# A change to a kernel

A Trainium2 kernel in raw Bass. Each change is traced through the code before it is run; then its result is given, and at the end why.

## The inputs

From the reference program:

~~~python
D_MODEL = 1024
BATCH = 1
SEQ = 256
DEPTH = 1
GRID_W = 64
EPS = 1e-6
GLA_HEADS = 4
GLA_DK = 64
GLA_DV = 128
GLA_RANK = 16
GLA_NORMALIZER = 16.0
GLA_CHUNK = 64
ATT_HEADS = 8
ATT_KV_HEADS = 2
ATT_DH = 64
Q_BLOCK = 128
ROPE_THETA = 10000.0
N_EXPERTS = 32
TOP_K = 4
D_FF = D_MODEL
SWIGLU_ALPHA = 1.702
SWIGLU_LIMIT = 7.0
EXPERT_BLOCK = 256
GLA_QK = GLA_HEADS * GLA_DK
GLA_V = GLA_HEADS * GLA_DV
ATT_Q = ATT_HEADS * ATT_DH
ATT_KV = ATT_KV_HEADS * ATT_DH
D_MIX = GLA_V + ATT_Q
IN_SPLITS = (GLA_QK, GLA_QK, GLA_V, GLA_V, GLA_RANK, GLA_RANK, ATT_Q, ATT_KV, ATT_KV)
D_IN = GLA_QK * 2 + GLA_V * 2 + GLA_RANK * 2 + ATT_Q + ATT_KV * 2
kernel_name = "hybrid_gla_axialgqa_moe_encoder"
_drawn_inputs = setup_inputs
def setup_inputs(seed: int = 0) -> dict:
    key = jax.random.key(seed)
    ks = jax.random.split(key, 20)
    f32 = jnp.float32
    L = DEPTH
    def nrm(k, shape, scale):
        return jax.random.normal(k, shape, f32) * scale
    def gain(k, shape):
        return 1.0 + 0.05 * jax.random.normal(k, shape, f32)
    return {
        "x": nrm(ks[0], (BATCH, SEQ, D_MODEL), 1.0),
        "mix_norm_g": gain(ks[1], (L, D_MODEL)),
        "w_in": nrm(ks[2], (L, D_MODEL, D_IN), D_MODEL ** -0.5),
        "w_gate_f": nrm(ks[3], (L, GLA_RANK, GLA_QK), GLA_RANK ** -0.5),
        "b_gate_f": nrm(ks[4], (L, GLA_QK), 0.1),
        "w_gate_b": nrm(ks[5], (L, GLA_RANK, GLA_QK), GLA_RANK ** -0.5),
        "b_gate_b": nrm(ks[6], (L, GLA_QK), 0.1),
        "gla_head_g": gain(ks[7], (L, GLA_DV)),
        "q_norm_g": gain(ks[8], (L, ATT_DH)),
        "k_norm_g": gain(ks[9], (L, ATT_DH)),
        "w_out": nrm(ks[10], (L, D_MIX, D_MODEL), D_MIX ** -0.5),
        "ffn_norm_g": gain(ks[11], (L, D_MODEL)),
        "w_router": nrm(ks[12], (L, D_MODEL, N_EXPERTS), D_MODEL ** -0.5),
        "b_router": nrm(ks[13], (L, N_EXPERTS), 0.01),
        "w1": nrm(ks[14], (L, N_EXPERTS, D_MODEL, 2 * D_FF), D_MODEL ** -0.5),
        "b1": nrm(ks[15], (L, N_EXPERTS, 2 * D_FF), 0.02),
        "w2": nrm(ks[16], (L, N_EXPERTS, D_FF, D_MODEL), D_FF ** -0.5),
        "b2": nrm(ks[17], (L, N_EXPERTS, D_MODEL), 0.02),
        "final_norm_g": gain(ks[18], (D_MODEL,)),
    }
def setup_inputs(seed=0):
    import zlib
    import numpy as np
    out = dict(_drawn_inputs(seed))
    spreads = {}
    factors = {'q_norm_g': 4.03, 'k_norm_g': 3.393, 'b1': 5.42, 'b2': 6.244}
    for name, (base, spread) in spreads.items():
        noise = np.random.default_rng([zlib.crc32(name.encode()), seed]).standard_normal(out[name].shape)
        drawn = base * np.exp(spread * noise) if base else spread * noise
        out[name] = __import__('jax').numpy.asarray(drawn.astype(out[name].dtype))
    for name, factor in factors.items():
        out[name] = (out[name] * factor).astype(out[name].dtype)
    return out
~~~

## The kernel

This version passes the check below. Parts that the changes do not touch are left out, as marked.

~~~python
from contextlib import ExitStack
import numpy as np
import concourse.bass as bass
from concourse import mybir
F32 = mybir.dt.float32
I32 = mybir.dt.int32
U32 = mybir.dt.uint32
BF16 = mybir.dt.bfloat16
ALU = mybir.AluOpType
ACT = mybir.ActivationFunctionType
AX = mybir.AxisListType
P = 128
SEQ = 256
TILES = SEQ // P
D = 1024
KD = D // P
# ... lines 17 to 21 left out
HEADS, KV_HEADS, DH = 8, 2, 64
ROPE_THETA = 10000.0
EXPERTS, TOP_K, FF = 32, 4, 1024
# ... lines 25 to 35 left out
CAP = 64
GROUPS = P // CAP
ROUNDS = SEQ // CAP
FG = FF // GROUPS
SUB = FG // P
SLOTS = 16
SLOT = 2048
B1_ROWS = (32, 64)
FIN_G_ROW = 96
# ... lines 45 to 50 left out
UNROLL = 4
# ... lines 52 to 57 left out
def shape_constants():
    p = np.arange(P)
    ident = np.eye(P)
    iota = np.tile(np.arange(CAP), (P, GROUPS))
    before = (p[:, None] < p[None, :]) * 1.0
    ones = np.ones((P, P))
# ... lines 64 to 76 left out
def encoder_layer(nc, x, w_in, w_out, w_router, w1, b1, w2, b2, gate_w, columns, rows, final_g,
                  c_keep, c_front, later, split, out):
    ctx = ExitStack()
    with ctx:
# ... lines 81 to 86 left out
        tok = sb("tok", [P, TILES, D])
        ckeep = sb("ckeep", [P, 4 * P])
        ident, iota, before, ones = (ckeep[:, i * P:(i + 1) * P] for i in range(4))
        biases = sb("biases", [P, D])
        b2_sb = biases[0:EXPERTS, :]
        b1_sb = [biases[r:r + GROUPS, :] for r in B1_ROWS]
        split_sb = sb("split_sb", [P, P])
        wr_sb = sb("wr_sb", [P, KD, EXPERTS])
# ... lines 95 to 97 left out
        stat = sb("stat", [P, 144])
        extra = sb("extra", [1, 4], I32)
        fin_g = biases[FIN_G_ROW:FIN_G_ROW + 1, :]
# ... lines 101 to 157 left out
        logit = back(TILES, EXPERTS)
# ... lines 159 to 161 left out
        chosen = back(TILES, EXPERTS)
# ... lines 163 to 169 left out
        gatedT = back(TILES, P)
        xg = back(KD * CAP)
        assert back.at <= KD * SEQ
        reuse = Carve(work, at_gatedT)
        hit = reuse(TILES, TOP_K * EXPERTS)
        back = Carve(work, KD * SEQ + EARLY * SLOT)
        at_glu = back.at
        glu = back(FG)
        lin = back(FG)
        sig = back(FG)
        hidT = back(SUB, P)
        part0 = back(TILES * D // 2).bitcast(BF16).rearrange("p (t d) -> p t d", d=D)
        gateT = back(SEQ)
        res = back(D // GROUPS)
        reuse = Carve(work, at_glu)
        left = reuse(TILES, D)
        assert back.at <= WORK
        parts12 = tok.bitcast(BF16).rearrange("p t (i d) -> p t i d", i=PARTS - 1)
        parts = [[part0[:, t, :]] + [parts12[:, t, i, :] for i in range(PARTS - 1)] for t in range(TILES)]
        bank = [ctx.enter_context(nc.psum_tensor(f"bank{i}", [P, 512], F32))[:, :] for i in range(8)]
        names = """x0_in x1_in ident_in col_in const_in w_out_att_in w_out_gla_in fin_g_in fin_g_ps stored
# ... lines 191 to 193 left out
            gv_sb gr_sig swish_ps sg_done qkT_ps qkT_sb
            score_ps nmax_done prob_done prob_normed probT_ps probT_a probT_v attT_ps attT_sb att_used
            backward_ps mix_ps mix_a mix_done ogla_ps ogla_sq ogla_var ogla_rstd ogla_sb
            glaT_ps glaT_v glaT_a h_ps h_done hsq var2 rstd2 hT_ps hT_v hT_a
            n2_done part0 left1 part1 part2
# ... lines 199 to 205 stand in the diff
        slot_in = [sem(f"slot_in{s}") for s in range(SLOTS)]
        early_in = [sem(f"early_in{s}") for s in range(EARLY)]
        b1_in = [sem(f"b1_in{i}") for i in range(2)]
        Y = (0, 1, 3, 4)
        block = ctx.enter_context(nc.Block())
# ... lines 211 to 214 left out
        def by_half(chunk):
            return chunk.rearrange("p (j n) -> p j n", n=D)
        @block.sync
        def _(sp):
            sp.dma_start(h[:, 0, :], x[0:P, :]).then_inc(S.x0_in, 16)
            sp.dma_start(ckeep, c_keep).then_inc(S.ident_in, 16)
            sp.dma_start(h[:, 1, :], x[P:SEQ, :]).then_inc(S.x1_in, 16)
            sp.dma_start(col, columns).then_inc(S.col_in, 16)
            for k in range(KD):
                sp.dma_start(w_in_sb[:, k, :], w_in[k * P:(k + 1) * P, :]).then_inc(win_in[k], 16)
                if k == 2:
                    sp.dma_start(cfront, c_front).then_inc(S.const_in, 16)
                    sp.dma_start(row, rows).then_inc(S.const_in, 16)
                    sp.dma_start(wg[0:2 * RANK, :], gate_w).then_inc(S.const_in, 16)
            sp.dma_start(later_sb, later).then_inc(S.const_in, 16)
            sp.dma_start(wr_sb, w_router.rearrange("p (k e) -> p k e", e=EXPERTS)).then_inc(S.const_in, 16)
            for r in B1_ROWS:
# ... lines 232 to 237 stand in the diff
                    .then_inc(S.w_out_att_in, 16)
            sp.dma_start(w_out_gla, w_out[0:GLA_V, :].rearrange("(k p) n -> p k n", p=P)).then_inc(S.w_out_gla_in, 16)
            def load(to, loaded, e, r):
                if r < W1_CHUNKS:
                    sp.dma_start(to, w1[e, r * P:(r + 1) * P, :]).then_inc(loaded, 16)
# ... lines 243 to 251 stand in the diff
                load(early[i], early_in[i], (SLOTS + i) // PER_EXPERT, (SLOTS + i) % PER_EXPERT)
            for s in range(9):
                sp.wait_ge(S.pass3, min(KD, ((s + 1) * SLOT - 1) // D_IN + 1))
                first_ring(s)
            sp.wait_ge(S.kk_done, 1)
            load_early(0)
            sp.wait_ge(S.mix_ps, 2)
            for s in range(9, 12):
                first_ring(s)
            sp.wait_ge(S.attT_ps, ATT_PAIRS)
            for i in range(1, EARLY):
                load_early(i)
            sp.wait_ge(S.att_used, 1)
            for s in range(12, 14):
                first_ring(s)
# ... lines 267 to 274 stand in the diff
                c = SLOTS + used
                q, r = divmod(c, PER_EXPERT)
                if r == 0:
                    sp.wait_ge(S.chunk_used, it * PER_BODY + ((q - 2) * PER_EXPERT + W1_CHUNKS))
                    load_b1(q, e)
                sp.wait_ge(S.chunk_used, it * PER_BODY + (used + 1))
                load(slot(slot_of(c)), slot_in[slot_of(c)], e, r)
            for c in range(FIRST, FIRST + SLOTS):
                q, r = divmod(c, PER_EXPERT)
                sp.wait_ge(S.chunk_used, c - FIRST + 1)
                if r == 0:
                    sp.wait_ge(S.chunk_used, (q - 2) * PER_EXPERT + W1_CHUNKS)
                    load_b1(q, q)
                load(slot(slot_of(c)), slot_in[slot_of(c)], q, r)
            bodies = EXPERTS // UNROLL
            with sp.Fori(0, rounds * bodies + (bodies - 1)) as it:
                for used in range(FIRST, FIRST + PER_BODY):
                    refill(it, used, (it * UNROLL + (SLOTS + used) // PER_EXPERT) % EXPERTS)
            last = rounds * bodies + (bodies - 1)
            for used in range(FIRST, PER_BODY - SLOTS):
                refill(last, used, EXPERTS - UNROLL + (SLOTS + used) // PER_EXPERT)
# ... lines 296 to 302 stand in the diff
        def _(pool):
            minus_half = stat[:, 64:96]
            pool.memset(minus_half, -0.5).then_inc(S.pool_step, 1)
            pool.wait_ge(S.pool_step, 1)
            def rsqrt(to, of, n):
# ... lines 308 to 313 left out
            pool.tensor_tensor(wr_sb, wr_sb, ffn_g.rearrange("p (k o) -> p k o", o=1).broadcast_to([P, KD, EXPERTS]), ALU.mult)\
# ... lines 315 to 319 left out
            pool.tensor_tensor(sg8, sg8, head_g.rearrange("p (o d) -> p o d", o=1).broadcast_to([P, TILES * GLA_HEADS, DV]),
                               ALU.mult).then_inc(S.sg_done, 1)
            pool.wait_ge(S.ogla_var, 1)
            rsqrt(stat[:, 56:64], stat[:, 48:56], 8).then_inc(S.ogla_rstd, 1)
            for t in range(TILES):
                pool.wait_ge(S.var2, t + 1)
                rsqrt(stat[:, 4 + t:5 + t], stat[:, 2 + t:3 + t], 1).then_inc(S.rstd2, 1)
                if t == 0:
                    pool.wait_ge(S.n2_done, 1)
                    pool.wait_ge(S.part0, 1)
                    pool.tensor_tensor(left[:, 0, :], tok[:, 0, :], parts[0][0], ALU.subtract).then_inc(S.left1, 1)
            for t in range(TILES):
                pool.wait_ge(S.part1, t + 1)
                pool.tensor_tensor(parts[t][2], left[:, t, :], parts[t][1], ALU.subtract).then_inc(S.part2, 1)
            for t in range(TILES):
                pool.wait_ge(S.var3, t + 1)
                rsqrt(stat[:, 4 + t:5 + t], stat[:, 2 + t:3 + t], 1).then_inc(S.rstd3, 1)
        @block.scalar
        def _(act):
            act.wait_ge(S.x0_in, 16)
            nc.scalar.activation(rot.rearrange("p a b -> p (a b)")[:, 0:D], h[:, 0, :], ACT.Square,
                                 accum_out=stat[:, 0:1]).then_inc(S.sq_done, 1)
            act.wait_ge(S.col_in, 16)
            for k in (2, 3, 6, 7):
                act.wait_ge(S.xT_ps, k // 2 + 1)
                nc.scalar.activation(turned[:, k, :], bank[7][:, (k % 2) * SEQ:(k % 2 + 1) * SEQ], ACT.Copy,
                                     scale=mix_g[:, k:k + 1]).then_inc(S.xT_a, 1)
            act.wait_ge(S.rms_ps, 1)
            nc.scalar.activation(rms, bank[6][:, 0:SEQ], ACT.Copy).then_inc(S.rms_sb, 1)
            act.wait_ge(S.rstd_done, TILES)
            act.wait_ge(S.pass1, 1)
            for t in range(TILES):
                inv = stat[:, 4 + t:5 + t]
                nc.scalar.activation(raw[:, t, 0:ATT_Q].rearrange("p (b k d) -> p k b d", k=KV_HEADS, d=DH),
                                     bank[3 + t][:, :].rearrange("p (k b d) -> p k b d", k=KV_HEADS, d=DH), ACT.Copy,
                                     scale=inv).then_inc(S.raw_sb, 1)
            for t in range(TILES):
                inv = stat[:, 4 + t:5 + t]
                nc.scalar.activation(raw[:, t, ATT_Q:QK], bank[5][:, t * SEQ:t * SEQ + ATT_KV], ACT.Copy,
                                     scale=inv).then_inc(S.raw_sb, 1)
                nc.scalar.activation(av[:, t, :], bank[5][:, t * SEQ + ATT_KV:(t + 1) * SEQ], ACT.Copy,
                                     scale=inv).then_inc(S.raw_sb, 1)
# ... lines 362 to 364 left out
            nc.scalar.activation(gA, gA, ACT.Exp, scale=-1.0).then_inc(S.gabs, 1)
# ... lines 366 to 368 left out
            nc.scalar.activation(rot, raw, ACT.Square).then_inc(S.raw_sq, 1)
            act.wait_ge(S.arg_done, 1)
            nc.scalar.activation(gX, gA, ACT.Exp, scale=1.0 / GLA_NORMALIZER).then_inc(S.exp_done, 1)
            act.wait_ge(S.exp_done, 1)
            nc.scalar.activation(gA, gA, ACT.Exp, scale=-1.0 / GLA_NORMALIZER).then_inc(S.exp_done, 1)
            act.wait_ge(S.arg_done, 2)
            nc.scalar.activation(gB, gB, ACT.Exp, scale=1.0 / GLA_NORMALIZER).then_inc(S.exp_done, 1)
            nc.scalar.activation(gM, gM, ACT.Exp, scale=1.0 / GLA_NORMALIZER).then_inc(S.exp_done, 1)
            act.wait_ge(S.pass2, KD)
            for t in range(TILES):
                nc.scalar.activation(gv[:, t, :], bank[6 + t][:, :], ACT.Copy, scale=stat[:, 4 + t:5 + t]).then_inc(S.gv_sb, 1)
            act.wait_ge(S.pass3, KD)
            for t in range(TILES):
                nc.scalar.activation(sg[:, t, :], bank[3 + t][:, :], ACT.Sigmoid, scale=stat[:, 4 + t:5 + t]).then_inc(S.gr_sig, 1)
            def weights_out(i):
# ... lines 384 to 386 left out
                nc.scalar.activation(probT[:, 0, :], bank[6][:, :], ACT.Copy).then_inc(S.probT_a, 1)
            def gla_scores(pair):
                act.wait_ge(S.mix_ps, pair + 1)
                nc.scalar.activation(mix[2 * pair], bank[3][:, :], ACT.Copy).then_inc(S.mix_a, 1)
# ... lines 391 to 406 left out
            for j in range(2):
                act.wait_ge(S.attT_ps, 2 * j + 2)
                nc.scalar.activation(turned[:, 4 + 2 * j:6 + 2 * j, :], bank[j][:, :].rearrange("p (b t) -> p b t", t=SEQ),
                                     ACT.Copy).then_inc(S.attT_sb, 1)
            act.wait_ge(S.ogla_ps, 1)
            for t in range(TILES):
                nc.scalar.activation(tok[:, t, 0:GLA_V], bank[3 + t][:, :], ACT.Square).then_inc(S.ogla_sq, 1)
            act.wait_ge(S.glaT_ps, 2)
            nc.scalar.activation(turned[:, 0:4, P:SEQ], bank[2][:, :].rearrange("p (k t) -> p k t", t=P),
                                 ACT.Copy).then_inc(S.glaT_a, 1)
            for t in range(TILES):
                act.wait_ge(S.h_done, 2 * t + 2)
                nc.scalar.activation(left[:, t, :], h[:, t, :], ACT.Square, accum_out=stat[:, t:t + 1]).then_inc(S.hsq, 1)
                if t == 0:
                    act.wait_ge(S.rstd2, 1)
                    nc.scalar.activation(parts[0][0], h[:, 0, :], ACT.Copy, scale=stat[:, 4:5]).then_inc(S.part0, 1)
            for t in range(TILES):
                act.wait_ge(S.hT_ps, 2 * t + 2)
                nc.scalar.activation(turned[:, 4:8, t * P:(t + 1) * P], bank[(2, 7)[t]][:, :].rearrange("p (k t) -> p k t", t=P),
                                     ACT.Copy).then_inc(S.hT_a, 1)
            act.wait_ge(S.rstd2, 2)
            nc.scalar.activation(parts[1][0], h[:, 1, :], ACT.Copy, scale=stat[:, 5:6]).then_inc(S.part0, 1)
            for t in range(TILES):
                act.wait_ge(S.left1, t + 1)
                nc.scalar.activation(parts[t][1], left[:, t, :], ACT.Copy).then_inc(S.part1, 1)
            act.wait_ge(S.top_done, 1)
            for t in range(TILES):
                nc.scalar.activation(weight[:, t, :], logit[:, t, :], ACT.Exp, bias=stat[:, 6 + t:7 + t])\
                    .then_inc(S.wexp_done, 1)
            def expert(n):
# ... lines 437 to 443 stand in the diff
                    .then_inc(S.gatedT_sb, 1)
                act.wait_ge(S.chunk_used, (n + 1) * PER_EXPERT)
                nc.scalar.activation(res, bank[2][:, :], ACT.Copy).then_inc(S.res_ready, 1)
            for n in range(UNROLL):
                expert(n)
            bodies = EXPERTS // UNROLL
            act.wait_ge(S.extra_done, 1)
            rounds = act.value_load(extra[0:1, 0:1], min_val=0, max_val=ROUNDS - 1)
            with act.Fori(1, rounds * bodies + bodies) as it:
# ... lines 453 to 461 stand in the diff
            def step(ins):
                steps[0] += 1
                ins.then_inc(S.dve_step, 1)
                dve.wait_ge(S.dve_step, steps[0])
            def mean_eps(out_, in_, n):
                return nc.vector.tensor_scalar(out_, in_, 1.0 / n, EPS, ALU.mult, ALU.add)
            dve.wait_ge(S.x1_in, 16)
            step(nc.vector.scalar_tensor_tensor(swp.rearrange("p a b -> p (a b)")[:, 0:D], h[:, 1, :], 1.0, h[:, 1, :],
                                                ALU.mult, ALU.mult, accum_out=stat[:, 1:2]))
            dve.wait_ge(S.sq_done, 1)
            for t in range(TILES):
                mean_eps(stat[:, 2 + t:3 + t], stat[:, t:t + 1], D).then_inc(S.var_done, 1)
            dve.wait_ge(S.col_in, 16)
            for k in (0, 1, 4, 5):
                dve.wait_ge(S.xT_ps, k // 2 + 1)
                nc.vector.tensor_scalar(turned[:, k, :], bank[6][:, (k % 2) * SEQ:(k % 2 + 1) * SEQ], mix_g[:, k:k + 1], None,
                                        ALU.mult).then_inc(S.xT_v, 1)
            dve.wait_ge(S.rstd_done, TILES)
            dve.wait_ge(S.ident_in, 16)
            for t in range(TILES):
                last = nc.vector.tensor_scalar(diag[:, t * P:(t + 1) * P], ident, stat[:, 4 + t:5 + t], None, ALU.mult)
            last.then_inc(S.diag_done, 1)
            dve.wait_ge(S.const_in, 16 * 8)
            for i, g in enumerate((q_g, k_g)):
                scale = DH ** -0.5 if i == 0 else 1.0
                for t in range(TILES):
                    nc.vector.scalar_tensor_tensor(tab[:, i, 0, t * DH:(t + 1) * DH], cos[:, t, :], scale, g,
                                                   ALU.mult, ALU.mult)
# ... lines 490 to 498 left out
            nc.vector.tensor_tensor(zg[0:2 * RANK, :], bank[2][0:2 * RANK, 0:SEQ], rms[0:2 * RANK, :], ALU.mult).then_inc(S.zg_sb, 1)
            rms2 = rms.rearrange("p (o t) -> p o t", o=1).broadcast_to([P, 2, SEQ])
            for i, scale in enumerate((DK ** -0.5, 1.0)):
                nc.vector.scalar_tensor_tensor(gqk[:, i, :].rearrange("p (g t) -> p g t", g=2),
                                               bank[i][:, :].rearrange("p (g t) -> p g t", g=2), scale, rms2,
                                               ALU.mult, ALU.mult).then_inc(S.gqk_sb, 1)
# ... lines 505 to 532 left out
            mean_eps(stat[:, 8:28], stat[:, 28:48], DH).then_inc(S.hvar_done, 1)
# ... lines 534 to 548 left out
            nc.vector.tensor_tensor(rot.rearrange("p t (h d) -> p (t h) d", d=DH), rot.rearrange("p t (h d) -> p (t h) d", d=DH),
                                    stat[:, 28:48].rearrange("p (h o) -> p h o", o=1).broadcast_to([P, TILES * NH, DH]),
                                    ALU.mult).then_inc(S.rope_done, 1)
# ... lines 552 to 556 left out
            for d in range(2):
                nc.vector.tensor_tensor(pairs(gX, d), pairs(gX, d), q2, ALU.mult).then_inc(S.gla_ready, 1)
                nc.vector.tensor_tensor(pairs(gA, d), pairs(gA, d), k2, ALU.mult).then_inc(S.gla_ready, 1)
# ... lines 560 to 564 left out
            for d in range(2):
                nc.vector.tensor_tensor(pairs(gB, d), pairs(gB, d), q2, ALU.mult).then_inc(S.gla_ready, 1)
# ... lines 567 to 587 left out
            def row_maxima(i):
# ... lines 589 to 594 left out
                nc.vector.tensor_scalar(nm, nm, -1.0, None, ALU.mult).then_inc(S.nmax_done, 1)
# ... lines 596 to 624 left out
            for t in range(TILES):
                nc.vector.scalar_tensor_tensor(sg[:, t, :], bank[3 + t][:, :], stat[:, 4 + t:5 + t], sg[:, t, :],
                                               ALU.mult, ALU.mult).then_inc(S.swish_ps, 1)
# ... lines 628 to 641 left out
            mean_eps(stat[:, 48:56], stat[:, 56:64], DV).then_inc(S.ogla_var, 1)
            dve.wait_ge(S.ogla_rstd, 1)
            dve.wait_ge(S.sg_done, 1)
            for t in range(TILES):
                last = nc.vector.tensor_tensor(g8[:, t, :, :], bank[3 + t][:, :].rearrange("p (h d) -> p h d", d=DV),
                                               stat[:, 56 + 4 * t:60 + 4 * t].rearrange("p (h o) -> p h o", o=1)
                                               .broadcast_to([P, GLA_HEADS, DV]), ALU.mult)
            step(last)
            for t in range(TILES):
                nc.vector.tensor_tensor(tok[:, t, 0:GLA_V], tok[:, t, 0:GLA_V], sg[:, t, :], ALU.mult)\
# ... lines 652 to 654 left out
            for t in range(TILES):
                dve.wait_ge(S.h_ps, t + 1)
                for nb in range(2):
                    nc.vector.tensor_tensor(h[:, t, nb * 512:(nb + 1) * 512], bank[Y[2 * t + nb]][:, :],
                                            h[:, t, nb * 512:(nb + 1) * 512], ALU.add).then_inc(S.h_done, 1)
                dve.wait_ge(S.hsq, t + 1)
                mean_eps(stat[:, 2 + t:3 + t], stat[:, t:t + 1], D).then_inc(S.var2, 1)
                if t == 0:
                    dve.wait_ge(S.rstd2, 1)
                    nc.vector.tensor_scalar(tok[:, 0, :], h[:, 0, :], stat[:, 4:5], None, ALU.mult).then_inc(S.n2_done, 1)
# ... lines 665 to 668 left out
            dve.wait_ge(S.rstd2, 2)
            step(nc.vector.tensor_scalar(tok[:, 1, :], h[:, 1, :], stat[:, 5:6], None, ALU.mult))
            dve.wait_ge(S.part0, 2)
            dve.wait_ge(S.left1, 1)
            nc.vector.tensor_tensor(left[:, 1, :], tok[:, 1, :], parts[1][0], ALU.subtract).then_inc(S.left1, 1)
# ... lines 674 to 680 stand in the diff
                last = nc.vector.max(top[:, t, :], logit[:, t, :])
            step(last)
            for t in range(TILES):
                last = nc.vector.tensor_scalar(stat[:, 6 + t:7 + t], top[:, t, 0:1], -1.0, None, ALU.mult)
            last.then_inc(S.top_done, 1)
            topu = topi.bitcast(U32).rearrange("p (t k) -> p t k", k=8)
            for t in range(TILES):
                last = nc.vector.max_index(topu[:, t, :], top[:, t, :], logit[:, t, :])
            step(last)
            step(nc.vector.tensor_copy(topf, topu))
# ... lines 691 to 693 left out
                                               topf[:, t, 0:TOP_K].rearrange("p (k o) -> p k o", o=1).broadcast_to([P, TOP_K, EXPERTS]),
                                               ALU.is_equal)
            step(last)
            for t in range(TILES):
                last = nc.vector.tensor_reduce(chosen[:, t, :], hit[:, t, :].rearrange("p (k e) -> p e k", e=EXPERTS), AX.X, ALU.add)
# ... lines 699 to 705 stand in the diff
                dve.wait_ge(S.wexp_done, TILES)
                step(nc.vector.tensor_tensor(weight, weight, chosen, ALU.mult))
                step(nc.vector.tensor_reduce(stat[:, 8:10], weight, AX.X, ALU.add))
                step(nc.vector.reciprocal(stat[:, 10:12], stat[:, 8:10]))
                step(nc.vector.memset(gate_t, 0.0))
                for t in range(TILES):
                    for r in range(ROUNDS):
                        last = nc.vector.tensor_scalar(gate_t[:, t, r * EXPERTS:(r + 1) * EXPERTS], weight[:, t, :],
                                                       stat[:, 10 + t:11 + t], None, ALU.mult)
                last.then_inc(S.tables_done, 1)
                for r in range(1, ROUNDS):
# ... lines 717 to 723 stand in the diff
                step(nc.vector.tensor_reduce(stat[0:1, 16:17], stat[0:1, 13:12 + ROUNDS], AX.X, ALU.add))
                nc.vector.tensor_copy(extra[0:1, 0:1], stat[0:1, 16:17]).then_inc(S.extra_done, 1)
                dve.wait_ge(S.tables_done, 1)
            def gather_mask(n):
                for t in range(TILES):
                    last = nc.vector.tensor_scalar(onehot[:, t, :], iota[:, 0:CAP], rank_t[:, t, bass.ds(n, 1)], None,
                                                   ALU.is_equal)
                last.then_inc(S.onehot_ready, 1)
            def gathered_out(n):
                dve.wait_ge(S.gathered, n + 1)
                nc.vector.tensor_tensor(xg.rearrange("p (k c) -> p k c", c=CAP), bank[6][:, :].rearrange("p (k c) -> p k c", c=CAP),
                                        ffn_g.rearrange("p (k o) -> p k o", o=1).broadcast_to([P, KD, CAP]), ALU.mult)\
                    .then_inc(S.xg_ready, 1)
            def expert(n):
                dve.wait_ge(S.gatedT_ps, n)
                for t in range(TILES):
                    last = nc.vector.tensor_scalar(gated[:, t, :], iota, rank_t[:, t, bass.ds(n, 1)],
                                                   gate_t[:, t, bass.ds(n, 1)], ALU.is_equal, ALU.mult)
                last.then_inc(S.gated_ready, 1)
                dve.wait_ge(S.gathered, n + 1)
                gather_mask(n + 1)
                dve.wait_ge(S.chunk_used, n * PER_EXPERT + W1_CHUNKS)
                nc.vector.tensor_scalar(glu, bank[2][:, :], LIMIT, None, ALU.min).then_inc(S.glu_ready, 1)
                nc.vector.tensor_scalar(lin, bank[5][:, :], LIMIT, -LIMIT, ALU.min, ALU.max).then_inc(S.dve_step, 1)
                dve.wait_ge(S.dve_step, n * 2 + (base + 1))
                nc.vector.scalar_tensor_tensor(lin, lin, 1.0, glu, ALU.add, ALU.mult).then_inc(S.dve_step, 1)
                dve.wait_ge(S.dve_step, n * 2 + (base + 2))
                dve.wait_ge(S.sig_ready, n + 1)
                nc.vector.tensor_tensor(lin, lin, sig, ALU.mult).then_inc(S.hid_ready, 1)
                gathered_out(n + 1)
# ... lines 754 to 757 left out
            nc.vector.tensor_copy(gateT[0:EXPERTS, :], bank[7][0:EXPERTS, 0:SEQ]).then_inc(S.gateT_sb, 1)
            base = steps[0]
            for n in range(UNROLL):
                expert(n)
            bodies = EXPERTS // UNROLL
            dve.wait_ge(S.extra_done, 1)
            rounds = dve.value_load(extra[0:1, 0:1], min_val=0, max_val=ROUNDS - 1)
            with dve.Fori(1, rounds * bodies + bodies) as it:
                for q in range(UNROLL):
                    expert(it * UNROLL + q)
# ... lines 768 to 786 stand in the diff
            pe.wait_ge(S.ident_in, 16)
            pe.wait_ge(S.x0_in, 16)
            pe.wait_ge(S.x1_in, 16)
            for pair in range(KD // 2):
                if pair >= 2:
                    pe.wait_ge(S.xT_v if pair == 2 else S.xT_a, 2)
                for k in (2 * pair, 2 * pair + 1):
                    for t in range(TILES):
                        o = (k % 2) * SEQ + t * P
                        last = nc.tensor.transpose(bank[6 + pair % 2][:, o:o + P], h[:, t, k * P:(k + 1) * P], ident)
                last.then_inc(S.xT_ps, 1)
            def xT(k, t=None):
                return turned[:, k, :] if t is None else turned[:, k, t * P:(t + 1) * P]
            for k in range(KD):
                pe.wait_ge(win_in[k], 16)
                pe.wait_ge((S.xT_v, S.xT_a)[k // 2 % 2], 2 * (k // 4) + k % 2 + 1)
                a, z = k == 0, k == KD - 1
                def put(o, l, r, first):
                    return mm(o, l, r, start=a and first, stop=z, skip_group_check=True)
                w = w_in_sb[:, k, :]
                put(bank[2][0:2 * RANK, 0:SEQ], w[:, C_ZG:C_AQ], xT(k), True)
                for i, c0 in enumerate((C_GQ, C_GK)):
                    for pair in range(2):
                        put(bank[i][:, pair * SEQ:(pair + 1) * SEQ], w[:, c0 + pair * P:c0 + (pair + 1) * P], xT(k), pair == 0)
                for t in range(TILES):
                    put(bank[3 + t][:, :], xT(k, t), w[:, C_AQ:C_AK], True)
                    last = put(bank[5][:, t * SEQ:(t + 1) * SEQ], xT(k, t), w[:, C_AK:D_IN], t == 0)
# ... lines 814 to 946 left out
            def turn_heads(k0, done):
                for t, b in enumerate((5, 2)):
                    for k in range(4):
                        last = nc.tensor.transpose(bank[b][:, k * P:(k + 1) * P], tok[:, t, (k0 + k) * P:(k0 + k + 1) * P], ident)
# ... lines 951 to 953 left out
            for t in range(TILES):
                if t == 1:
                    pe.wait_ge(S.ogla_sb, TILES)
                for k in range(4):
                    for nb in range(2):
                        last = mm(bank[Y[2 * t + nb]][:, :], xT(4 + k, t), w_out_att[:, k, nb * 512:(nb + 1) * 512],
                                  start=k == 0, stop=False, skip_group_check=True)
# ... lines 961 to 964 left out
            for t in range(TILES):
                pe.wait_ge((S.glaT_v, S.glaT_a)[t], 1)
                for k in range(4):
                    for nb in range(2):
                        last = mm(bank[Y[2 * t + nb]][:, :], xT(k, t), w_out_gla[:, k, nb * 512:(nb + 1) * 512],
                                  start=False, stop=k == 3, skip_group_check=True)
                last.then_inc(S.h_ps, 1)
            pe.wait_ge(S.wr_done, 1)
            for t in range(TILES):
                for half, b in enumerate(((5, 2), (6, 7))[t]):
                    pe.wait_ge(S.h_done, 2 * t + half + 1)
                    for k in range(4):
                        kb = half * 4 + k
                        last = nc.tensor.transpose(bank[b][:, k * P:(k + 1) * P], h[:, t, kb * P:(kb + 1) * P], ident)
                    last.then_inc(S.hT_ps, 1)
            for t in range(TILES):
# ... lines 981 to 1005 stand in the diff
                for k in range(KD):
                    for i in range(PARTS):
                        for t in range(TILES):
# ... lines 1009 to 1021 stand in the diff
                if first and c < SLOTS:
                    pe.wait_ge(slot_in[c], 16)
                    return slot(c)
                if first and c < FIRST:
                    pe.wait_ge(early_in[c - SLOTS], 16)
# ... lines 1027 to 1039 stand in the diff
                    for j in range(GROUPS):
                        for g in range(2):
                            last = mm(bank[(2, 5)[g]][j * CAP:(j + 1) * CAP, :], xg[:, k * CAP:(k + 1) * CAP],
# ... lines 1043 to 1065 stand in the diff
                        for j in range(GROUPS):
                            last = mm(bank[2][j * CAP:(j + 1) * CAP, :], hidT[:, s, half * CAP:(half + 1) * CAP],
                                      chunk[:, half, j * 512:(j + 1) * 512], start=s == 0 and half == 0,
                                      stop=s == SUB - 1 and half == GROUPS - 1, skip_group_check=True)
                    last.then_inc(S.chunk_used, 1)
# ... lines 1071 to 1078 stand in the diff
            with pe.Fori(1, rounds * bodies + bodies) as it:
# ... lines 1080 to 1093 stand in the diff
    from concourse.bass_utils import run_bass_kernel_spmd
    def by_partition(v):
        return np.asarray(v).reshape(-1, P).T
    gate_w = np.zeros((2 * RANK, 2 * GLA_QK), np.float32)
    gate_w[0:RANK, 0:GLA_QK] = np.asarray(w_gate_f)[0]
# ... lines 1099 to 1103 left out
    arrays = {
# ... lines 1105 to 1107 left out
        "w_router": np.asarray(w_router)[0].reshape(KD, P, EXPERTS).transpose(1, 0, 2).reshape(P, KD * EXPERTS),
        "w1": np.asarray(w1)[0],
        "b1": np.asarray(b1)[0],
# ... lines 1111 to 1119 left out
        "split": (i[None, :] // CAP == np.arange(GROUPS)[:, None]).astype(np.float32),
# ... lines 1121 to 1131 left out
~~~

## The check

Each version is built for the chip and then run in the instruction-level simulator with its race detector on. The run must end, and the outputs must be finite and agree with the reference within bounds. A version can fail by a data race, a semaphore race, a deadlock, NaN or inf, wrong values, a read of memory that it has not written, or a refusal by the build. The simulator fills memory that was never written with NaN and refuses most reads of bytes that still belong to an earlier tile.

## Change 1, to the kernel above

~~~diff
--- before.py
+++ after.py
@@ -199,7 +199,7 @@
             logit_ps top_done wexp_done chosen_done rank_ps count_ps tables_done gateT_ps gateT_sb extra_done
             onehot_ready gathered xg_ready glu_ready sig_ready hid_ready combined
             gated_ready gatedT_ps gatedT_sb hidT_ps hidT_sb res_ready chunk_used
-            y_done ysq var3 rstd3 fin_done
+            y_done y_gained ysq ysum var3 rstd3 fin_a fin_v
             act_step dve_step pool_step""".split()
         S = type("Semaphores", (), {n: sem(n) for n in names})
         win_in = [sem(f"win_in{k}") for k in range(KD)]
@@ -232,6 +232,11 @@
                 sp.dma_start(split_sb[r:r + GROUPS, :], split).then_inc(S.const_in, 16)
             sp.dma_start(b2_sb, b2).then_inc(S.const_in, 16)
             sp.dma_start(fin_g, final_g).then_inc(S.fin_g_in, 16)
+            def load_b1(n, e):
+                sp.dma_start(b1_sb[n % 2].rearrange("j (g f) -> j g f", g=2),
+                             b1[e].rearrange("(g j f) -> j g f", g=2, j=GROUPS)).then_inc(b1_in[n % 2], 16)
+            load_b1(0, 0)
+            load_b1(1, 1)
             for kv in range(KV_HEADS):
                 sp.dma_start(w_out_att[kv * DH:(kv + 1) * DH, :, :],
                              w_out[GLA_V + kv * 4 * DH:GLA_V + (kv + 1) * 4 * DH, :].rearrange("(b p) n -> p b n", p=DH))\
@@ -243,9 +248,6 @@
                 else:
                     s = r - W1_CHUNKS
                     sp.dma_start(by_half(to), w2[e].rearrange("(j s p) n -> s p j n", j=GROUPS, p=P)[s]).then_inc(loaded, 16)
-            def load_b1(n, e):
-                sp.dma_start(b1_sb[n % 2].rearrange("j (g f) -> j g f", g=2),
-                             b1[e].rearrange("(g j f) -> j g f", g=2, j=GROUPS)).then_inc(b1_in[n % 2], 16)
             def first_ring(s):
                 load(slot(s), slot_in[s], s // PER_EXPERT, s % PER_EXPERT)
             def load_early(i):
@@ -267,8 +269,6 @@
             sp.wait_ge(S.h_ps, TILES)
             for s in range(14, SLOTS):
                 first_ring(s)
-            load_b1(0, 0)
-            load_b1(1, 1)
             sp.wait_ge(S.extra_done, 1)
             rounds = sp.value_load(extra[0:1, 0:1], min_val=0, max_val=ROUNDS - 1)
             def refill(it, used, e):
@@ -296,7 +296,7 @@
             for t in range(TILES):
                 for nb in range(2):
                     cols = slice(nb * 512, (nb + 1) * 512)
-                    sp.wait_ge(S.fin_done, 2 * t + nb + 1)
+                    sp.wait_ge((S.fin_a, S.fin_v)[nb], t + 1)
                     sp.dma_start(out[t * P:(t + 1) * P, cols], tok[:, t, cols]).then_inc(S.stored, 16)
             sp.wait_ge(S.stored, 16 * 2 * TILES)
         @block.gpsimd
@@ -437,7 +437,7 @@
                 act.wait_ge(S.glu_ready, n + 1)
                 nc.scalar.activation(sig, glu, ACT.Sigmoid, scale=ALPHA).then_inc(S.sig_ready, 1)
                 act.wait_ge(S.hidT_ps, n + 1)
-                nc.scalar.activation(hidT, bank[7][:, :].rearrange("p (s q) -> p s q", q=P), ACT.Copy)\
+                nc.scalar.activation(hidT, bank[5][:, :].rearrange("p (s q) -> p s q", q=P), ACT.Copy)\
                     .then_inc(S.hidT_sb, 1)
                 act.wait_ge(S.gatedT_ps, n + 1)
                 nc.scalar.activation(gatedT, bank[7][:, 0:SEQ].rearrange("p (t q) -> p t q", q=P), ACT.Copy)\
@@ -453,9 +453,14 @@
                 for q in range(UNROLL):
                     expert(it * UNROLL + q)
             for t in range(TILES):
-                act.wait_ge(S.y_done, t + 1)
-                nc.scalar.activation(tok[:, t, :], h[:, t, :], ACT.Square,
-                                     accum_out=stat[:, t:t + 1]).then_inc(S.ysq, 1)
+                for nb in range(2):
+                    act.wait_ge(S.y_done, 2 * t + nb + 1)
+                    nc.scalar.activation(left[:, t, nb * 512:(nb + 1) * 512], h[:, t, nb * 512:(nb + 1) * 512], ACT.Square,
+                                         accum_out=stat[:, 8 + 2 * t + nb:9 + 2 * t + nb]).then_inc(S.ysq, 1)
+            for t in range(TILES):
+                act.wait_ge(S.rstd3, t + 1)
+                act.wait_ge(S.y_gained, t + 1)
+                nc.scalar.activation(tok[:, t, 0:512], tok[:, t, 0:512], ACT.Copy, scale=stat[:, 4 + t:5 + t]).then_inc(S.fin_a, 1)
         @block.vector
         def _(dve):
             steps = [0]
@@ -674,7 +679,7 @@
             dve.wait_ge(S.logit_ps, 1)
             dve.wait_ge(S.rstd2, TILES)
             for t in range(TILES):
-                last = nc.vector.scalar_tensor_tensor(logit[:, t, :], bank[5][:, t * EXPERTS:(t + 1) * EXPERTS],
+                last = nc.vector.scalar_tensor_tensor(logit[:, t, :], bank[3][:, t * EXPERTS:(t + 1) * EXPERTS],
                                                       stat[:, 4 + t:5 + t], router_b, ALU.mult, ALU.add)
             step(last)
             for t in range(TILES):
@@ -699,7 +704,7 @@
             last.then_inc(S.chosen_done, 1)
             step(nc.vector.memset(rank_t, -1.0))
             dve.wait_ge(S.rank_ps, 1)
-            ranks = bank[2][:, 0:TILES * EXPERTS].rearrange("p (t e) -> p t e", e=EXPERTS)
+            ranks = bank[0][:, 0:TILES * EXPERTS].rearrange("p (t e) -> p t e", e=EXPERTS)
             step(nc.vector.scalar_tensor_tensor(rank, ranks, 1.0, chosen, ALU.add, ALU.mult))
             step(nc.vector.tensor_scalar(rank_t[:, :, 0:EXPERTS], rank, -1.0, None, ALU.add))
             def tables():
@@ -717,7 +722,7 @@
                     last = nc.vector.tensor_scalar(rank_t[:, :, r * EXPERTS:(r + 1) * EXPERTS], rank, -1.0 - CAP * r, None, ALU.add)
                 step(last)
                 dve.wait_ge(S.count_ps, 1)
-                step(nc.vector.tensor_reduce(stat[0:1, 12:13], bank[7][0:1, 0:EXPERTS], AX.X, ALU.max))
+                step(nc.vector.tensor_reduce(stat[0:1, 12:13], bank[1][0:1, 0:EXPERTS], AX.X, ALU.max))
                 for r in range(1, ROUNDS):
                     last = nc.vector.tensor_scalar(stat[0:1, 12 + r:13 + r], stat[0:1, 12:13], CAP * r + 0.5, None, ALU.is_gt)
                 step(last)
@@ -768,19 +773,25 @@
             for t in range(TILES):
                 dve.wait_ge(S.combined, rounds * (TILES * EXPERTS) + (TILES * (EXPERTS - 1) + t + 1))
                 for nb in range(2):
-                    last = nc.vector.tensor_tensor(h[:, t, nb * 512:(nb + 1) * 512], bank[Y[2 * t + nb]][:, :],
-                                                   h[:, t, nb * 512:(nb + 1) * 512], ALU.add)
-                last.then_inc(S.y_done, 1)
-            for t in range(TILES):
-                dve.wait_ge(S.ysq, t + 1)
-                mean_eps(stat[:, 2 + t:3 + t], stat[:, t:t + 1], D).then_inc(S.var3, 1)
-            dve.wait_ge(S.fin_g_ps, 1)
-            for t in range(TILES):
-                dve.wait_ge(S.rstd3, t + 1)
+                    nc.vector.tensor_tensor(h[:, t, nb * 512:(nb + 1) * 512], bank[Y[2 * t + nb]][:, :],
+                                            h[:, t, nb * 512:(nb + 1) * 512], ALU.add).then_inc(S.y_done, 1)
+            for t in range(TILES):
+                if t == 0:
+                    dve.wait_ge(S.fin_g_ps, 1)
                 for nb in range(2):
                     cols = slice(nb * 512, (nb + 1) * 512)
-                    nc.vector.scalar_tensor_tensor(tok[:, t, cols], h[:, t, cols], stat[:, 4 + t:5 + t], bank[(2, 5)[nb]][:, :],
-                                                   ALU.mult, ALU.mult).then_inc(S.fin_done, 1)
+                    last = nc.vector.tensor_tensor(tok[:, t, cols], h[:, t, cols], bank[5 + nb][:, :], ALU.mult)
+                last.then_inc(S.y_gained, 1)
+                dve.wait_ge(S.ysq, 2 * t + 2)
+                nc.vector.tensor_tensor(stat[:, t:t + 1], stat[:, 8 + 2 * t:9 + 2 * t], stat[:, 9 + 2 * t:10 + 2 * t], ALU.add)\
+                    .then_inc(S.ysum, 1)
+                dve.wait_ge(S.ysum, t + 1)
+                mean_eps(stat[:, 2 + t:3 + t], stat[:, t:t + 1], D).then_inc(S.var3, 1)
+            for t in range(TILES):
+                dve.wait_ge(S.rstd3, t + 1)
+                dve.wait_ge(S.y_gained, t + 1)
+                nc.vector.tensor_scalar(tok[:, t, 512:D], tok[:, t, 512:D], stat[:, 4 + t:5 + t], None, ALU.mult)\
+                    .then_inc(S.fin_v, 1)
         @block.tensor
         def _(pe):
             mm = nc.tensor.matmul
@@ -981,25 +992,36 @@
                 for k in range(KD):
                     if k % 4 == 0:
                         pe.wait_ge((S.hT_v, S.hT_a)[k // 4], t + 1)
-                    last = mm(bank[5][:, t * EXPERTS:(t + 1) * EXPERTS], xT(k, t), wr_sb[:, k, :], start=k == 0, stop=k == KD - 1)
+                    last = mm(bank[3][:, t * EXPERTS:(t + 1) * EXPERTS], xT(k, t), wr_sb[:, k, :], start=k == 0, stop=k == KD - 1)
             last.then_inc(S.logit_ps, 1)
+            def split_of(n):
+                return split_sb[B1_ROWS[n]:B1_ROWS[n] + GROUPS, :]
+            def start_hidden(n, q, it):
+                pe.wait_ge(b1_in[q % 2], (it * (UNROLL // 2) + (q // 2 + 1)) * 16)
+                for g in (1, 0):
+                    if g == 0 and n is not None:
+                        pe.wait_ge(S.res_ready, n)
+                    mm(bank[(2, 5)[g]][:, :], split_of(q % 2), b1_sb[q % 2][:, g * FG:(g + 1) * FG], start=True, stop=False,
+                       skip_group_check=True)
+            start_hidden(None, 0, 0)
             pe.wait_ge(S.chosen_done, 1)
-            mm(bank[2][:, 0:EXPERTS], before, chosen[:, 0, :], start=True, stop=True)
-            mm(bank[2][:, EXPERTS:2 * EXPERTS], ones, chosen[:, 0, :], start=True, stop=False)
-            mm(bank[2][:, EXPERTS:2 * EXPERTS], before, chosen[:, 1, :], start=False, stop=True).then_inc(S.rank_ps, 1)
-            mm(bank[7][:, 0:EXPERTS], ones, chosen[:, 0, :], start=True, stop=False)
-            mm(bank[7][:, 0:EXPERTS], ones, chosen[:, 1, :], start=False, stop=True).then_inc(S.count_ps, 1)
-            def start_rows():
+            mm(bank[0][:, 0:EXPERTS], before, chosen[:, 0, :], start=True, stop=True)
+            mm(bank[0][:, EXPERTS:2 * EXPERTS], ones, chosen[:, 0, :], start=True, stop=False)
+            mm(bank[0][:, EXPERTS:2 * EXPERTS], before, chosen[:, 1, :], start=False, stop=True).then_inc(S.rank_ps, 1)
+            mm(bank[1][:, 0:EXPERTS], ones, chosen[:, 0, :], start=True, stop=False)
+            mm(bank[1][:, 0:EXPERTS], ones, chosen[:, 1, :], start=False, stop=True).then_inc(S.count_ps, 1)
+            def turn_gates():
                 pe.wait_ge(S.tables_done, 1)
-                pe.wait_ge(S.extra_done, 1)
                 for t in range(TILES):
                     last = nc.tensor.transpose(bank[7][0:EXPERTS, t * P:(t + 1) * P], gate_t[:, t, 0:EXPERTS], ident)
                 last.then_inc(S.gateT_ps, 1)
-                pe.wait_ge(S.gateT_sb, 1)
-                for t in range(TILES):
-                    for nb in range(2):
-                        mm(bank[Y[2 * t + nb]][:, :], gateT[0:EXPERTS, t * P:(t + 1) * P], b2_sb[:, nb * 512:(nb + 1) * 512],
-                           start=True, stop=False, skip_group_check=True)
+            def start_row(i):
+                t, nb = divmod(i, 2)
+                if i == 0:
+                    pe.wait_ge(S.gateT_sb, 1)
+                    pe.wait_ge(S.extra_done, 1)
+                mm(bank[Y[i]][:, :], gateT[0:EXPERTS, t * P:(t + 1) * P], b2_sb[:, nb * 512:(nb + 1) * 512],
+                   start=True, stop=False, skip_group_check=True)
             def gather(n):
                 pe.wait_ge(S.onehot_ready, n + 1)
                 pe.wait_ge(S.xg_ready, n)
@@ -1009,13 +1031,12 @@
                             last = mm(bank[6][:, k * CAP:(k + 1) * CAP], parts[t][i][:, k * P:(k + 1) * P], onehot[:, t, :],
                                       start=i == 0 and t == 0, stop=i == PARTS - 1 and t == TILES - 1)
                 last.then_inc(S.gathered, 1)
-            def combine(t, stop=False):
-                for j in range(GROUPS):
-                    last = mm(bank[Y[2 * t + j]][:, :], gatedT[j * CAP:(j + 1) * CAP, t, :], res[j * CAP:(j + 1) * CAP, :],
-                              start=False, stop=stop, skip_group_check=True)
-                last.then_inc(S.combined, 1)
-            def split_of(n):
-                return split_sb[B1_ROWS[n]:B1_ROWS[n] + GROUPS, :]
+            def combine(i, stop=False):
+                t, j = divmod(i, 2)
+                last = mm(bank[Y[i]][:, :], gatedT[j * CAP:(j + 1) * CAP, t, :], res[j * CAP:(j + 1) * CAP, :],
+                          start=False, stop=stop, skip_group_check=True)
+                if j == 1:
+                    last.then_inc(S.combined, 1)
             def loaded(q, r, it):
                 c = q * PER_EXPERT + r
                 first = isinstance(it, int)
@@ -1027,13 +1048,9 @@
                     return early[c - SLOTS]
                 pe.wait_ge(slot_in[slot_of(c)], (it * LOADS_PER_BODY + ((c - EARLY) // SLOTS + 1)) * 16)
                 return slot(slot_of(c))
-            def expert(n, q, it, first=False):
-                pe.wait_ge(b1_in[q % 2], (it * (UNROLL // 2) + (q // 2 + 1)) * 16)
-                for g in (1, 0):
-                    if g == 0 and not first:
-                        pe.wait_ge(S.res_ready, n)
-                    mm(bank[(2, 5)[g]][:, :], split_of(q % 2), b1_sb[q % 2][:, g * FG:(g + 1) * FG], start=True, stop=False,
-                       skip_group_check=True)
+            def expert(n, q, it, first=False, second=False):
+                if not first:
+                    start_hidden(n, q, it)
                 pe.wait_ge(S.xg_ready, n + 1)
                 for k in range(W1_CHUNKS):
                     chunk = loaded(q, k, it)
@@ -1043,23 +1060,24 @@
                                       chunk[:, g * FF + j * FG:g * FF + (j + 1) * FG], start=False, stop=k == KD - 1,
                                       skip_group_check=True)
                     last.then_inc(S.chunk_used, 1)
-                if first:
-                    start_rows()
-                else:
-                    combine(0)
+                    if second and k % 2 == 0:
+                        start_row(k // 2)
+                    if not first and k % 2 == 1:
+                        combine(k // 2)
                 gather(n + 1)
                 pe.wait_ge(S.hid_ready, n + 1)
-                pe.wait_ge(S.gatedT_sb, n)
                 for s in range(SUB):
-                    last = nc.tensor.transpose(bank[7][:, s * P:(s + 1) * P], lin[:, s * P:(s + 1) * P], ident)
+                    last = nc.tensor.transpose(bank[5][:, s * P:(s + 1) * P], lin[:, s * P:(s + 1) * P], ident)
                 last.then_inc(S.hidT_ps, 1)
-                if not first:
-                    combine(1)
                 pe.wait_ge(S.gated_ready, n + 1)
-                pe.wait_ge(S.hidT_sb, n + 1)
+                if first:
+                    pe.wait_ge(S.gateT_sb, 1)
+                else:
+                    pe.wait_ge(S.gatedT_sb, n)
                 for t in range(TILES):
                     last = nc.tensor.transpose(bank[7][:, t * P:(t + 1) * P], gated[:, t, :], ident)
                 last.then_inc(S.gatedT_ps, 1)
+                pe.wait_ge(S.hidT_sb, n + 1)
                 for s in range(W2_CHUNKS):
                     chunk = by_half(loaded(q, W1_CHUNKS + s, it))
                     for half in range(GROUPS):
@@ -1071,8 +1089,9 @@
             for t in range(TILES):
                 pe.wait_ge(S.part2, t + 1)
             gather(0)
+            turn_gates()
             for q in range(UNROLL):
-                expert(q, q, 0, first=q == 0)
+                expert(q, q, 0, first=q == 0, second=q == 1)
             bodies = EXPERTS // UNROLL
             pe.wait_ge(S.extra_done, 1)
             rounds = pe.value_load(extra[0:1, 0:1], min_val=0, max_val=ROUNDS - 1)
@@ -1080,14 +1099,13 @@
                 for q in range(UNROLL):
                     expert(it * UNROLL + q, q, it)
             pe.wait_ge(S.res_ready, rounds * EXPERTS + EXPERTS)
-            for t in range(TILES):
-                combine(t, stop=True)
-                if t == 0:
-                    pe.wait_ge(S.fin_g_in, 16)
-                    for nb in range(2):
-                        last = mm(bank[(2, 5)[nb]][:, :], ones[FIN_G_ROW:FIN_G_ROW + 1, :], fin_g[:, nb * 512:(nb + 1) * 512],
-                                  start=True, stop=True)
-                    last.then_inc(S.fin_g_ps, 1)
+            for i in range(4):
+                combine(i, stop=True)
+            pe.wait_ge(S.fin_g_in, 16)
+            for nb in range(2):
+                last = mm(bank[5 + nb][:, :], ones[FIN_G_ROW:FIN_G_ROW + 1, :], fin_g[:, nb * 512:(nb + 1) * 512],
+                          start=True, stop=True)
+            last.then_inc(S.fin_g_ps, 1)
 def kernel(x, mix_norm_g, w_in, w_gate_f, b_gate_f, w_gate_b, b_gate_b, gla_head_g, q_norm_g, k_norm_g,
            w_out, ffn_norm_g, w_router, b_router, w1, b1, w2, b2, final_norm_g):
     import concourse.bacc as bacc
~~~

### Trace

1. The diff, in order.
 - Names: `fin_done` goes; `y_gained`, `ysum`, `fin_a` and `fin_v` come.
 - Sync: `load_b1(0, 0)` and `load_b1(1, 1)` move ahead of the `w_out` loads. The stores wait on `fin_a` or `fin_v`.
 - Scalar: `hidT` is read from bank 5 instead of 7. The tail squares h in halves into `left` with sums in `stat[:, 8:12]`, then scales `tok[:, t, 0:512]`.
 - Vector: logits are read from bank 3, ranks from bank 0, counts from bank 1. The tail increments `y_done` per half, multiplies h by the gain from banks 5 and 6 into `tok`, adds the half sums, and scales `tok[:, t, 512:D]`.
 - Tensor: logits, ranks and counts move to banks 3, 0 and 1. `start_hidden` is split out and called early. `turn_gates` and `start_row` replace `start_rows`. `combine` takes i in 0..3. `hidT` transposes go to bank 5. The final gain rows go to banks 5 and 6.

2. Early `b1` loads. `biases` is its own `sb` allocation. Rows 32-33 and 64-65 take b1, rows 0-31 take b2, and row 96 takes the gain. `load_b1` is defined before its first use and later refills keep their `chunk_used` waits. -style loads stay: each `b1_in[i]` still gets one first load of 16, and `start_hidden(None, 0, 0)` awaits that of `b1_in[0]` as (0 + 0 + 1) * 16. Uses of `biases` in omitted lines cannot be seen.

3. Do the logits overwrite bank 3 before h has read it? Bank 3 is `Y[2]`, read by Vector for t=1. The h transposes for t=1 wait `h_done` 3 and 4 and stand before the logit matmuls. All four Y banks are therefore read by then, which also frees banks 0 and 1 for ranks and counts.

4. Early `start_hidden`: it writes bank 5, then bank 2. Those held the t=0 h transposes. The t=1 logit matmuls wait `hT_v` and `hT_a` at 2, so the evacuations are over. `split_sb` arrived under `const_in`, and Vector waits 16*8 of that long before its `hT_v` increments; the loads count 3+1+1+2+1 = 8. The access closes.

5. `turn_gates` writes bank 7 after `tables_done`. Its former tenant, the last h transpose, was drained by `hT_a` 2. Could it deadlock? It follows `gather(0)` on Tensor, and `tables_done` increments before Vector waits `count_ps`, whose matmuls are earlier on Tensor. `start_row(0)` in expert 1 waits `gateT_sb` and `extra_done`, so rank and count reads of banks 0 and 1 are over.

6. Expert n, first trips. n=0 skips `start_hidden` and combines nothing. n=1 runs `start_row` at k=0,2,4,6 and `combine` at k=1,3,5,7, so row i is seeded at k=2i and added to at 2i+1. `res_ready` 1 is awaited in `start_hidden(1, 1, 0)`. `combined` gains one at i=1 and one at i=3, two per expert as before. The final targets 63 and 64 plus 64*rounds are met.

7. Bank 5 in the expert: Vector reads it for `lin` before `hid_ready`; Tensor waits `hid_ready` n+1 before transposing into it; Scalar copies it and increments `hidT_sb`, which Tensor awaits before W2. The next `start_hidden` therefore finds bank 5 free. Bank 7: the gated transposes wait `gatedT_sb` n, or `gateT_sb` at n=0. The old `gatedT` SBUF data is overwritten only after `gatedT_ps` n+1, behind all four combines; the Trainium skill's tensor page says matmuls complete in program order.

8. The final gain rows use `bank[5 + nb]`, so bank 6 is newly written there. Who used it last? In the last expert N, Tensor runs `gather(n + 1)` into bank 6 and increments `gathered`. Vector increments `hid_ready`, and only then runs `gathered_out(n + 1)`, which reads all of `bank[6]` and increments `xg_ready` to N+2. Does Tensor await that? Its later waits are `hid_ready` N+1, `gated_ready` N+1, `gatedT_sb` N, `hidT_sb` N+1, the slot loads, `res_ready` and `fin_g_in`.

9. Each of those is traced for a hidden edge. `hid_ready` and `gated_ready` come from Vector instructions issued before `gathered_out`. `hidT_sb` and `res_ready` come from Scalar, which waits on `glu_ready`, `hidT_ps`, `gatedT_ps` and `chunk_used`, none after the bank 6 read. The slot loads follow `chunk_used`. `pe.wait_ge(S.xg_ready, n)` stands only in `gather`, and the matching wait in `expert` is for N+1; no gather follows the last expert. So the read of bank 6 and the gain matmul into bank 6 have no order between them. The old code used banks 2 and 5, covered by `res_ready` and `hid_ready`. This is a race in the happens-before sense, even though W2 makes the real gap wide.

10. Vector tail, h. The adds write `h[:, t, ...]` and increment `y_done`, but Vector itself never waits on it. The next use on Vector, at t=0, is `nc.vector.tensor_tensor(tok[:, t, cols], h[:, t, cols], bank[5 + nb][:, :], ALU.mult)`, behind only `dve.wait_ge(S.fin_g_ps, 1)`. That semaphore comes from Tensor, which waits on no `y_done`. The earlier tail waited `ysq`, which follows `y_done` through Scalar. The vector page of the Trainium skill says same-engine read-after-write needs a semaphore, though one intervening operation removed the effect in measurement. Here the two t=1 adds lie between, so stale data is unlikely, but the dependence has no semaphore; the rest of this program puts `step` or another wait on such pairs.

11. For t=1 the read of `h[:, 1, :]` comes after `ysq` 2 and `ysum` 1. `ysum` 1 is incremented by a Vector instruction after all four adds, so with FIFO completion it covers them. Only t=0 is open.

12. Remaining tail. `ysq` 2t+2 covers both half sums; `ysum` orders the add before `mean_eps`; `rstd3` t+1 follows `var3`. `left` spans glu, lin, sig and hidT, 4*512 = 2048 floats, all finished by `combined`. `tok` holds parts read by the gathers, which precede the last combines on Tensor. `fin_a` and `fin_v` each reach t+1 before the store of their half. No count hangs, and nothing shown produces wrong values or an illegal operand.

13. Weighing: two unordered pairs stand. On every schedule there is no edge between the last `gathered_out` read of bank 6 and the gain matmul into it, and none on Vector between the h adds of t=0 and the gain multiply. Values would probably come out right, yet a race detector that goes by semaphores should report one of them. The forecast is a data race in the tail.

Verdict before the run: it fails with a data race (chance of passing: 8 in 100).

### Result

The version failed with a data race.

~~~text
PsumBankConflict: PSUM bank conflict (core 0): PE WRITE(bank6) and the earlier DVE READ(bank6) both use PSUM bank 6, partitions 0-31, and nothing orders them: the earlier instruction is DVE instruction #474 and engine PE is only synchronized with DVE instructions through #473.
Prior Instruction I-1515 : DVE TensorTensor wait:S[gathered]>=R[DVE_tmp_1512] out=[dt.float32@work_set+1408:[[14080, 128], [1, 512]]] in=[dt.float32@bank6_set:[[512, 128], [1, 512]], dt.float32@col_set+8:[[20, 128], [1, 8], [0, 64]]] op=AluOpType.mult  update:S[xg_ready]++1
Current Instruction I-3145 :  PE Matmult out=[dt.float32@bank6_set:[[512, 128], [1, 512]]] in=[dt.float32@biases_set+98816:[[1024, 1], [1, 512]], dt.float32@ckeep_set+49536:[[512, 1], [1, 128]]] start_tensor_calc=True stop_tensor_calc=True tile_size=(32, 128) tile_position=(96, 0)  update:S[fin_g_ps]++1
~~~

## Trying a fix

Steps 8 and 9 found it: DVE #474, updating `xg_ready`, is the last `gathered_out` reading `bank6`; the PE Matmult updating `fin_g_ps` writes it, synchronized only through #473. Tensor needs the final `xg_ready` count. Step 10's `h` pair needs a `y_done` wait too.

~~~diff
--- before.py
+++ after.py
@@ -779,4 +779,5 @@
                 if t == 0:
                     dve.wait_ge(S.fin_g_ps, 1)
+                    dve.wait_ge(S.y_done, 2 * TILES)
                 for nb in range(2):
                     cols = slice(nb * 512, (nb + 1) * 512)
@@ -1103,4 +1104,5 @@
                 combine(i, stop=True)
             pe.wait_ge(S.fin_g_in, 16)
+            pe.wait_ge(S.xg_ready, rounds * EXPERTS + (EXPERTS + 1))
             for nb in range(2):
                 last = mm(bank[5 + nb][:, :], ones[FIN_G_ROW:FIN_G_ROW + 1, :], fin_g[:, nb * 512:(nb + 1) * 512],
~~~

The last expert index is `rounds * EXPERTS + EXPERTS - 1`, and its `gathered_out` brings `xg_ready` to two more, the count now awaited. Vector reaches it once `gathered` is posted, so no cycle arises. `y_done` reaches 4 by the four adds before its wait. The count rests on one likely `gathered_out(0)` in left-out lines, which the wait for `n + 1` in `expert` supports. A further hidden race in the tail is the main risk. Chance of passing: 88 in 100.

The patched version passed the check.

The run confirms that the two waits together pass; no run tested either alone, and the patched version was not run on a chip. The `xg_ready` wait cures the race, its count resting on a likely left-out `gathered_out(0)`. The `y_done` wait supplies step 10's missing edge; asking for 4, it also holds the t=0 gain multiply for the t=1 adds, which that multiply does not need. No part of the change is given up.

## Why change 1 failed

The rule that decides the case is in the Trainium skill's PSUM page: accesses of two engines are guarded by bank and quadrant. The old gain banks 2 and 5 had their last Vector and Scalar reads covered by `hid_ready` and `res_ready`. On a chip W2 and Scalar's copies lie between the two accesses, so an overlap looks improbable, but nothing excludes it.

The trace in hindsight. Steps 8 and 9 decided it and hold: the missing `xg_ready` wait and the search for another edge. The counts of steps 4, 6 and 12 also hold when recounted: `const_in` 8, `combined` targets 63 and 64 plus 64·rounds, `left` 2048 floats. The second gap, step 10's read of h at t=0 behind only `fin_g_ps`, is closed in the patched version by `dve.wait_ge(S.y_done, 2 * TILES)`; whether the checker would report it was not run. The old tail had the `ysq` wait there. Step 2 admits unseen uses of `biases`; step 4 leans on left-out `hT_v` lines, step 5 on the left-out call of `tables()`, and the N + 2 of step 8 on a left-out first `gathered_out`.

To carry over. When a tail reuses a PSUM bank that a loop prefetches into, check that the writer is ordered, by its own wait or through other waits, after the reader of the last, surplus prefetch, since the loop's own wait may stop one short.
